# A change to a kernel

A Trainium2 kernel in Tile. Each change is traced through the code before it is run; then its result is given, and at the end why.

## The reference

~~~python
import jax
import jax.numpy as jnp
from jax import lax
import numpy as np
D_MODEL = 1024
BATCH = 1
SEQ = 1024
DEPTH = 1
DEC_BATCH = 8
DEC_SEQ = 4
PAST_LEN = 8192
PAGE_SIZE = 128
N_META = 16
CONV_WIDTH = 3
CONV_DIM = D_MODEL // 2
CONV_GROUPS = 8
RET_HEADS = 8
RET_HEAD_DIM = (D_MODEL // 2) // RET_HEADS
RET_DIM = RET_HEADS * RET_HEAD_DIM
MIX_DIM = CONV_DIM + RET_DIM
IN_COLS = 3 * CONV_DIM + 4 * RET_DIM
D_FF = -(-8 * D_MODEL // (3 * 256)) * 256
CHUNK = 128
ROPE_BASE = 10000.0
EPS = 1e-6
GN_EPS = 1e-5
kernel_name = 'hymba_conv_retnet_step'
def _log_gamma():
    return jnp.asarray(np.log1p(-(2.0 ** (-5.0 - np.arange(RET_HEADS)))), dtype=jnp.float32)
def _rmsnorm(x, g):
    xf = x.astype(jnp.float32)
    y = xf * lax.rsqrt(jnp.mean(xf * xf, axis=-1, keepdims=True) + EPS)
    return (y * g.astype(jnp.float32)).astype(x.dtype)
def _rope(t, pos):
    half = RET_HEAD_DIM // 2
    inv = ROPE_BASE ** (-jnp.arange(half, dtype=jnp.float32) / half)
    ang = pos[:, None] * inv[None, :]
    cos = jnp.cos(ang)[None, :, None, :]
    sin = jnp.sin(ang)[None, :, None, :]
    t1, t2 = t[..., :half], t[..., half:]
    return jnp.concatenate([t1 * cos - t2 * sin, t1 * sin + t2 * cos], axis=-1)
def _retention_block(S, q, k, v, log_gamma):
    L = q.shape[1]
    idx = jnp.arange(L, dtype=jnp.float32)
    diff = idx[:, None] - idx[None, :]
    decay = jnp.where(diff[None] >= 0,
                      jnp.exp(jnp.maximum(diff, 0.0)[None] * log_gamma[:, None, None]), 0.0)
    scores = jnp.einsum('nihd,njhd->nhij', q, k) * decay[None]
    intra = jnp.einsum('nhij,njhe->nihe', scores, v)
    q_decay = jnp.exp((idx + 1.0)[:, None] * log_gamma[None, :])
    cross = jnp.einsum('nihd,nhde->nihe', q * q_decay[None, :, :, None], S)
    k_decay = jnp.exp((L - 1.0 - idx)[:, None] * log_gamma[None, :])
    S_new = (jnp.exp(L * log_gamma)[None, :, None, None] * S
             + jnp.einsum('njhd,njhe->nhde', k * k_decay[None, :, :, None], v))
    return intra + cross, S_new
def _retention(q, k, v, S0, log_gamma):
    N, L, H, D = q.shape
    lead = L % CHUNK
    outs = []
    S = S0
    if lead:
        o, S = _retention_block(S, q[:, :lead], k[:, :lead], v[:, :lead], log_gamma)
        outs.append(o)
    n_chunks = (L - lead) // CHUNK
    if n_chunks:
        def split(t):
            return t[:, lead:].reshape(N, n_chunks, CHUNK, H, D).swapaxes(0, 1)
        def step(S_c, qkv):
            o_c, S_c = _retention_block(S_c, qkv[0], qkv[1], qkv[2], log_gamma)
            return S_c, o_c
        S, o = lax.scan(step, S, (split(q), split(k), split(v)))
        outs.append(o.swapaxes(0, 1).reshape(N, n_chunks * CHUNK, H, D))
    return jnp.concatenate(outs, axis=1), S
def _layer(x, pos, conv_buf, ret_state, log_gamma, norm1_g, w_in, w_conv, ret_norm_g, w_out,
           norm2_g, w_gate, w_up, w_down):
    N, L, _ = x.shape
    xn = _rmsnorm(x, norm1_g)
    z = xn @ w_in
    cuts = [CONV_DIM, 2 * CONV_DIM, 3 * CONV_DIM, 3 * CONV_DIM + RET_DIM,
            3 * CONV_DIM + 2 * RET_DIM, 3 * CONV_DIM + 3 * RET_DIM]
    b_gate, c_gate, h, q, k, v, g = jnp.split(z, cuts, axis=-1)
    u = c_gate * h
    ext = jnp.concatenate([conv_buf.astype(u.dtype), u], axis=1)
    conv = sum(w_conv[j] * ext[:, j:j + L] for j in range(CONV_WIDTH))
    conv_out = b_gate * conv
    new_conv_buf = ext[:, L:]
    qh = _rope(q.astype(jnp.float32).reshape(N, L, RET_HEADS, RET_HEAD_DIM), pos)
    kh = _rope(k.astype(jnp.float32).reshape(N, L, RET_HEADS, RET_HEAD_DIM), pos) * (RET_HEAD_DIM ** -0.5)
    vh = v.astype(jnp.float32).reshape(N, L, RET_HEADS, RET_HEAD_DIM)
    o, S_new = _retention(qh, kh, vh, ret_state.astype(jnp.float32), log_gamma)
    mu = jnp.mean(o, axis=-1, keepdims=True)
    var = jnp.mean(jnp.square(o - mu), axis=-1, keepdims=True)
    o = ((o - mu) * lax.rsqrt(var + GN_EPS)).reshape(N, L, RET_DIM) * ret_norm_g.astype(jnp.float32)
    ret_out = (jax.nn.silu(g.astype(jnp.float32)) * o).astype(x.dtype)
    x = x + jnp.concatenate([conv_out, ret_out], axis=-1) @ w_out
    xn = _rmsnorm(x, norm2_g)
    x = x + (jax.nn.silu(xn @ w_gate) * (xn @ w_up)) @ w_down
    return x, new_conv_buf, S_new.astype(x.dtype)
def setup_inputs(seed: int = 0) -> dict:
    key = jax.random.key(seed)
    ks = jax.random.split(key, 16)
    f32 = jnp.float32
    def nrm(k, shape, scale):
        return jax.random.normal(k, shape, f32) * scale
    return {
        'x_prompt': nrm(ks[0], (BATCH, SEQ, D_MODEL), 1.0),
        'x_sample': nrm(ks[1], (DEC_BATCH, DEC_SEQ, D_MODEL), 1.0),
        'state_conv': nrm(ks[2], (DEPTH, DEC_BATCH, CONV_WIDTH - 1, CONV_DIM), 1.0),
        'state_ret': nrm(ks[3], (DEPTH, DEC_BATCH, RET_HEADS, RET_HEAD_DIM, RET_HEAD_DIM), 1.0),
        'meta_tokens': nrm(ks[4], (N_META, D_MODEL), 1.0),
        'norm1_g': 1.0 + nrm(ks[5], (DEPTH, D_MODEL), 0.02),
        'w_in': nrm(ks[6], (DEPTH, D_MODEL, IN_COLS), D_MODEL ** -0.5),
        'w_conv': nrm(ks[7], (DEPTH, CONV_WIDTH, CONV_DIM), CONV_WIDTH ** -0.5),
        'ret_norm_g': 1.0 + nrm(ks[8], (DEPTH, RET_DIM), 0.02),
        'w_out': nrm(ks[9], (DEPTH, MIX_DIM, D_MODEL), MIX_DIM ** -0.5),
        'norm2_g': 1.0 + nrm(ks[10], (DEPTH, D_MODEL), 0.02),
        'w_gate': nrm(ks[11], (DEPTH, D_MODEL, D_FF), D_MODEL ** -0.5),
        'w_up': nrm(ks[12], (DEPTH, D_MODEL, D_FF), D_MODEL ** -0.5),
        'w_down': nrm(ks[13], (DEPTH, D_FF, D_MODEL), D_FF ** -0.5),
        'final_norm_g': 1.0 + nrm(ks[14], (D_MODEL,), 0.02),
    }
def reference(x_prompt, x_sample, state_conv, state_ret, meta_tokens, norm1_g, w_in, w_conv,
              ret_norm_g, w_out, norm2_g, w_gate, w_up, w_down, final_norm_g):
    log_gamma = _log_gamma()
    n_p = x_prompt.shape[0]
    meta = jnp.broadcast_to(meta_tokens.astype(x_prompt.dtype)[None], (n_p, N_META, D_MODEL))
    xp = jnp.concatenate([meta, x_prompt], axis=1)
    xs = x_sample
    pos_p = jnp.arange(xp.shape[1], dtype=jnp.float32)
    pos_s = PAST_LEN + jnp.arange(xs.shape[1], dtype=jnp.float32)
    conv_p, ret_p, conv_s, ret_s = [], [], [], []
    for l in range(DEPTH):
        params = (norm1_g[l], w_in[l], w_conv[l], ret_norm_g[l], w_out[l], norm2_g[l],
                  w_gate[l], w_up[l], w_down[l])
        zero_conv = jnp.zeros((n_p, CONV_WIDTH - 1, CONV_DIM), xp.dtype)
        zero_ret = jnp.zeros((n_p, RET_HEADS, RET_HEAD_DIM, RET_HEAD_DIM), jnp.float32)
        xp, cb_p, rs_p = _layer(xp, pos_p, zero_conv, zero_ret, log_gamma, *params)
        xs, cb_s, rs_s = _layer(xs, pos_s, state_conv[l], state_ret[l], log_gamma, *params)
        conv_p.append(cb_p)
        ret_p.append(rs_p)
        conv_s.append(cb_s)
        ret_s.append(rs_s)
    y_prompt = _rmsnorm(xp, final_norm_g)[:, N_META:]
    y_sample = _rmsnorm(xs, final_norm_g)
    return (y_prompt, y_sample, jnp.stack(conv_p), jnp.stack(ret_p), jnp.stack(conv_s), jnp.stack(ret_s))
_drawn_inputs = setup_inputs
def setup_inputs(seed=0):
    import zlib
    import numpy as np
    out = dict(_drawn_inputs(seed))
    spreads = {}
    factors = {'ret_norm_g': 8.0, 'norm2_g': 4.756, 'final_norm_g': 2.877}
    for name, (base, spread) in spreads.items():
        noise = np.random.default_rng([zlib.crc32(name.encode()), seed]).standard_normal(out[name].shape)
        drawn = base * np.exp(spread * noise) if base else spread * noise
        out[name] = jnp.asarray(drawn.astype(out[name].dtype))
    for name, factor in factors.items():
        out[name] = (out[name] * factor).astype(out[name].dtype)
    return out
~~~

## The kernel

This version passes the check below. Parts that the changes do not touch are left out, as marked.

~~~python
import contextlib
import numpy as np
import concourse.bass as bass
import concourse.bacc as bacc
import concourse.tile as tile
from concourse import mybir
from concourse.bass_utils import run_bass_kernel_spmd
from concourse.masks import make_identity
F32 = mybir.dt.float32
F32R = mybir.dt.float32r
AF = mybir.ActivationFunctionType
ALU = mybir.AluOpType
AX = mybir.AxisListType
P = 128
DM = 1024
SEQ = 1024
NS = 8
TS = 4
NSAMP = NS * TS
NMETA = 16
NTOK = SEQ + NSAMP
NALL = NTOK + NMETA
PAST = 8192
CW = 3
CD = 512
H = 8
HD = 64
NPAIR = H // 2
KT = DM // P
NFF = 22
EPS = 1e-6
GN_EPS = 1e-5
BASE = 10000.0
META = np.r_[12:16, 0:12]
SETS = 2
SW = 544
WALL = [544, 528]
WTOK = [544, 512]
OFF = [0, 544]
OOFF = [0, 544]
RB = 5 * P
HT = 528
SO = [0, 272]
PO = [240, 512]
NDP = 9
NPL = NFF - 2 * NDP
DBLOCKS = [(0, 2), (2, 4), (4, 6), (6, 9)]
C_CONV_B, C_CONV_C, C_CONV_H, C_Q, C_K, C_V, C_G = 0, 4, 8, 12, 16, 20, 24
def _tables():
    half = HD // 2
    inv = (BASE ** (-np.arange(half) / half)).astype(np.float32)
    pos = np.concatenate([
        NMETA + np.arange(SEQ // 2), np.tile(PAST + np.arange(TS), NS),
# ... lines 54 to 73 left out
    smask[:NSAMP] = scale * np.exp(-(t[:, None, None] + 1) * lg[None, :, None]) * (
        (t[None, None, :] >= t[:, None, None]) & (n[None, None, :] == n[:, None, None]))
    sgam = np.ones((P, H))
    sgam[:NSAMP] = np.exp((t + 1)[:, None] * lg[None, :])
    sgam2 = sgam * sgam / HD
# ... lines 79 to 94 left out
    offs, cols, at = {}, [], 0
    for k, a in parts.items():
        a = np.asarray(a, np.float32).reshape(P, -1)
        offs[k] = (at, a.shape[1])
        cols.append(a)
        at += a.shape[1]
    return (np.ascontiguousarray(cos_t), np.ascontiguousarray(sin_t),
            np.ascontiguousarray(np.concatenate(cols, axis=1)), offs)
def _build(nc, t, offs, ncols):
    with tile.TileContext(nc) as tc:
        _body(nc, tc, t, offs, ncols)
def _body(nc, tc, t, offs, ncols):
    PSUM = bass.MemoryType.PSUM
    V, S, G, T, D = nc.vector, nc.scalar, nc.gpsimd, nc.tensor, nc.sync
    HW = SW // 2
    with contextlib.ExitStack() as ctx:
        cst = ctx.enter_context(tc.tile_pool(name="cst", bufs=1))
        wts = ctx.enter_context(tc.tile_pool(name="wts", bufs=4))
        rows = ctx.enter_context(tc.tile_pool(name="rows", bufs=62))
        acc = ctx.enter_context(tc.tile_pool(name="acc", bufs=3, space=PSUM))
        aux = ctx.enter_context(tc.tile_pool(name="aux", bufs=2, space=PSUM))
        dram = ctx.enter_context(tc.tile_pool(name="dram", bufs=1, space=bass.MemoryType.DRAM))
        def ut(name, dt=F32):
            return rows.tile([P, SW], dt, tag="u", name=name)
        def v2(x, n):
            return x[:, :2 * n].rearrange("p (g n) -> p g n", g=2)
        ident = cst.tile([P, P], F32, name="ident")
        ones = cst.tile([P, P], F32, name="ones")
        V.memset(ones, 1.0)
        gains = cst.tile([P, 3 * KT + 4 + 4 * CW], F32, name="gains")
        g1 = gains[:, 0:KT]
        g2 = gains[:, KT:2 * KT]
        gf = gains[:, 2 * KT:3 * KT]
        rng = gains[:, 3 * KT:3 * KT + 4]
        wcv = gains[:, 3 * KT + 4:]
        def load_w(ap, n):
            raw = wts.tile([P, 512], F32, tag="wraw", name="wraw", bufs=5)
            D.dma_start(raw[:, :n], ap)
            return raw
        def split_u(raw, n):
            hi = wts.tile([P, 512], F32R, tag="whi", name="whi")
            S.activation(hi[:, :n], raw[:, :n], AF.Copy)
            lo = wts.tile([P, 512], F32R, tag="wlo", name="wlo")
            V.tensor_tensor(lo[:, :n], raw[:, :n], hi.bitcast(F32)[:, :n], ALU.subtract)
            return hi, lo
        def split_w(ap, n=1024):
            return [split_u(load_w(ap[:, o:min(n, o + 512)], min(512, n - o)), min(512, n - o))
                    for o in range(0, n, 512)]
        def split_x(src, n, name, gain=None):
            hi, lo = ut(name + "h", F32R), ut(name + "l", F32R)
            if gain is None:
                S.activation(hi[:, :n], src, AF.Copy)
                V.tensor_tensor(lo[:, :n], src, hi.bitcast(F32)[:, :n], ALU.subtract)
            else:
                S.activation(hi[:, :n], src, AF.Copy, scale=gain)
                V.scalar_tensor_tensor(lo[:, :n], src, gain, hi.bitcast(F32)[:, :n], ALU.mult, ALU.subtract)
            return hi, lo
        def bank(name):
            return acc.tile([P, 2, 512], F32, tag="acc", name=name)
        def mm_k(ps, w, k, xk, n, first, last, groups=(0, 1)):
            hi, lo = w[k // 4]
            sl = slice((k % 4) * P, (k % 4 + 1) * P)
            for i, (wt, part) in enumerate(((hi, 0), (hi, 1), (lo, 0))):
                for g in groups:
                    T.matmul(ps[:, g, :n], wt[:, sl], xk[part][:, g * n:(g + 1) * n],
                             start=(first and i == 0), stop=(last and i == 2))
        def proj(w, xs, n, name, fill=None):
            ps = bank(name)
            for k in range(len(xs)):
                mm_k(ps, w, k, xs[k], n, k == 0, k == len(xs) - 1)
                if fill is not None and k % 2 == 1:
                    next(fill, None)
            return ps[:, :, :n]
        def rsqrt(r, a, tmp):
            S.activation(tmp, a, AF.Sqrt)
            V.reciprocal(r, tmp)
            V.scalar_tensor_tensor(tmp, r, -0.5, r, ALU.mult, ALU.mult)
            V.tensor_tensor(tmp, tmp, a, ALU.mult)
            V.scalar_tensor_tensor(r, tmp, 1.5, r, ALU.add, ALU.mult)
        def rms_compact(sets, name):
            blocks = [(i, o, min(P, w - o)) for i, (_, w) in enumerate(sets) for o in range(0, w, P)]
            tot = len(blocks)
            ps = aux.tile([P, 512], F32, tag="aux", name=name + "p")
            a = cst.tile([P, 16], F32, tag="rms", name=name + "a", bufs=6)
            V.memset(a, 1.0)
            for q in range(len(sets[0][0])):
                for i, (c, o, n) in enumerate(blocks):
                    T.matmul(ps[:n, q * tot + i:q * tot + i + 1], sets[c][0][q][:, o:o + n], ones[:, 0:1],
                             start=True, stop=True)
                i = 0
                while i < tot:
                    j, n = i, blocks[i][2]
                    while j < tot and blocks[j][2] == n:
                        j += 1
                    if q == 0:
                        V.tensor_scalar(a[:n, i:j], ps[:n, i:j], 1.0 / DM, EPS, ALU.mult, ALU.add)
                    else:
                        V.scalar_tensor_tensor(a[:n, i:j], ps[:n, q * tot + i:q * tot + j], 1.0 / DM, a[:n, i:j],
                                               ALU.mult, ALU.add)
                    i = j
            r = cst.tile([P, 16], F32, tag="rms", name=name + "r", bufs=6)
            tmp = cst.tile([P, 16], F32, tag="rms", name=name + "t", bufs=6)
            rsqrt(r[:, :tot], a[:, :tot], tmp[:, :tot])
            return r, blocks
        def rms_rows(r, blocks, sets, name, dst):
            tot = len(blocks)
            pt = aux.tile([P, 512], F32, tag="aux", name=name + "q")
            T.transpose(pt[:tot, :P], r[:, :tot], ident)
            rt = cst.tile([16, P], F32, tag="rt", name=name + "rt", bufs=2)
            S.activation(rt[:tot], pt[:tot, :P], AF.Copy)
            dr = dram.tile([1, 16 * P], F32, name=name + "d")
            G.dma_start(dr[0, :tot * P].rearrange("(b p) -> b p", p=P), rt[:tot])
            for c in range(len(sets)):
                at = next(i for i, x in enumerate(blocks) if x[0] == c) * P
                for ap, o, w in dst[c]:
                    G.dma_start(ap, dr[0:1, at + o:at + o + w].broadcast_to([P, w]))
        def w_in(j):
            return split_w(t["w_in"][j])
        with contextlib.ExitStack() as mid_ctx:
            early_ctx = contextlib.ExitStack()
            early = early_ctx.enter_context(tc.tile_pool(name="early", bufs=1))
            xraw = [early.tile([P, NALL], F32, name=f"x{k}") for k in range(KT)]
            raws = [[x[:, OFF[s]:OFF[s] + WALL[s]] for s in range(SETS)] for x in xraw]
            def load_x(k, a=0, b=NALL):
                D.dma_start(xraw[k][:, a:b], t["x"][k * P:(k + 1) * P, a:b])
            def first_w(j):
                raw = [wts.tile([P, 512], F32, tag="wraw", name="wraw", bufs=5) for _ in range(2)]
                hi = [wts.tile([P, 512], F32R, tag="whi", name="whi") for _ in range(2)]
                lo = [wts.tile([P, 512], F32R, tag="wlo", name="wlo") for _ in range(2)]
                def load(a, b):
                    D.dma_start(raw[a // 4][:, (a % 4) * P:(a % 4 + b - a) * P], t["w_in"][j][:, a * P:b * P])
                def split(a, b):
                    sl = slice((a % 4) * P, (a % 4 + b - a) * P)
                    u = a // 4
                    S.activation(hi[u][:, sl], raw[u][:, sl], AF.Copy)
                    V.tensor_tensor(lo[u][:, sl], raw[u][:, sl], hi[u].bitcast(F32)[:, sl], ALU.subtract)
                return list(zip(hi, lo)), load, split
            wparts = ((0, 1), (1, 4), (4, 8))
            w0, l0, s0 = first_w(C_K)
            w1, l1, s1 = first_w(C_K + 1)
            l0(0, 1)
            load_x(0, 0, SW // 2)
            D.dma_start(gains, t["gains"])
            load_x(0, SW // 2, OFF[1])
            l1(0, 1)
            load_x(0, OFF[1], NALL)
            load_x(1)
            l0(1, 4)
            l1(1, 4)
            load_x(2)
            load_x(3)
            l0(4, 8)
            l1(4, 8)
            for k in range(4, KT):
                load_x(k)
            make_identity(nc, ident)
            xn = [[None] * KT for _ in range(SETS)]
            ss = [ut("ss") for _ in range(SETS)]
            first = [(w0, 0, bank("pk00")), (w0, 1, bank("pk01")), (w1, 0, bank("pk10"))]
            for k in range(KT):
                for a, b in wparts:
                    if k == a:
                        s0(a, b)
                        if a > 0:
                            s1(a, b)
                for s in range(SETS):
                    if k == 0 and s == 0:
                        h = SW // 2
                        hi, lo = ut("xnh", F32R), ut("xnl", F32R)
                        for c in (slice(0, h), slice(h, SW)):
                            S.activation(hi[:, c], raws[0][0][:, c], AF.Copy, scale=g1[:, 0:1])
                            V.scalar_tensor_tensor(lo[:, c], raws[0][0][:, c], g1[:, 0:1], hi.bitcast(F32)[:, c],
                                                   ALU.mult, ALU.subtract)
                        xn[0][0] = (hi, lo)
                        s1(0, 1)
                        continue
                    xn[s][k] = split_x(raws[k][s], WALL[s], "xn", g1[:, k:k + 1])
                for w, s, ps in first:
                    mm_k(ps, w, k, xn[s][k], WALL[s] // 2, k == 0, k == KT - 1)
            def stage(ps, s):
                n = WALL[s] // 2
                st = ut("stg")
                S.activation(v2(st, n), ps, AF.Copy)
                return v2(st, n)
# ... lines 279 to 282 left out
            for k in range(KT):
                for s in range(SETS):
                    n = WALL[s]
                    if k == 0:
                        S.activation(ss[s][:, :n], raws[k][s], AF.Square)
                    else:
                        S.activation(raws[k][s], raws[k][s], AF.Square)
                        V.tensor_tensor(ss[s][:, :n], ss[s][:, :n], raws[k][s], ALU.add)
            def rotate(ps, n):
                rot = ut("rot")
                for qd in range(4):
                    sw = qd ^ 1
                    S.activation(v2(rot[qd * 32:(qd + 1) * 32], n), ps[sw * 32:(sw + 1) * 32], AF.Copy)
                return rot
# ... lines 297 to 300 left out
            nsets = [([ss[s]], WALL[s]) for s in range(SETS)]
            rc, blocks = rms_compact(nsets, "n1")
            rstd = [ut("rstd") for _ in range(SETS)]
            w = w_in(C_K + 3)
            for s in range(SETS):
                staged.append(stage(proj(w, xn[s], nall[s], "pk3"), s))
                if s == 0:
                    rms_rows(rc, blocks, nsets, "n1", [[(rstd[s][:, :WALL[s]], 0, WALL[s])] for s in range(SETS)])
            cosr, sinr = [], []
            for s in range(SETS):
# ... lines 311 to 320 left out
            mid = mid_ctx.enter_context(tc.tile_pool(name="mid", bufs=1))
            tab = mid.tile([P, ncols], F32, name="tab")
            G.dma_start(tab, t["tab"])
            def tb(name):
                o, n = offs[name]
                return tab[:, o:o + n]
            def rope(ps, s, n, name):
                rot = rotate(ps, n)
                o = ut(name)
                V.tensor_tensor(v2(o, n), ps, v2(cosr[s], n), ALU.mult)
                V.tensor_tensor(rot[:, :2 * n], rot[:, :2 * n], sinr[s][:, :2 * n], ALU.mult)
                V.tensor_tensor(o[:, :2 * n], o[:, :2 * n], rot[:, :2 * n], ALU.add)
                return o
            kT = []
            vt = [mid.tile([P, 4, 512], F32, name=f"v{s}") for s in range(SETS)]
            vs = mid.tile([NSAMP, 512], F32, name="vs")
            vm = mid.tile([NMETA, 512], F32, name="vm")
            def v_rows(vT, j, s):
                pt = aux.tile([P, 4, P], F32, tag="aux", name="pvt")
                for b in range(4):
                    T.transpose(pt[:, b, :], vT[:, b * P:(b + 1) * P], ident)
                S.activation(vt[s][:, :, j * P:(j + 1) * P], pt, AF.Copy)
                ex, ne = (vs, NSAMP) if s == 0 else (vm, NMETA)
                pe = aux.tile([P, P], F32, tag="aux", name="pve")
                T.transpose(pe[:ne], vT[:, 512:512 + ne], ident)
                S.activation(ex[:, j * P:(j + 1) * P], pe[:ne], AF.Copy)
# ... lines 347 to 365 left out
            SC = slice(512, 544)
            state = mid.tile([P, NPAIR, P], F32, name="state")
            G.memset(state, 0.0)
            def group_norm(po, np_, gname, g2name):
                mu = mid.tile([P, H], F32, tag="gn", name="mu", bufs=8)
                V.tensor_reduce(mu[:np_], po[:np_], AX.X, ALU.add)
                V.tensor_scalar(mu[:np_], mu[:np_], -1.0 / HD, None, ALU.mult)
                d = mid.tile([P, H, HD], F32, tag="gd", name="d", bufs=2)
                V.tensor_tensor(d[:np_], po[:np_], mu[:np_].unsqueeze(2).broadcast_to([np_, H, HD]), ALU.add)
                sq = mid.tile([P, H, HD], F32, tag="gs", name="sq", bufs=1)
                S.activation(sq[:np_], d[:np_], AF.Square)
                a = mid.tile([P, H], F32, tag="gn", name="va", bufs=8)
                V.tensor_reduce(a[:np_], sq[:np_], AX.X, ALU.add)
                V.tensor_tensor(a[:np_], a[:np_], tb(g2name)[:np_], ALU.mult)
                V.tensor_scalar(a[:np_], a[:np_], GN_EPS, None, ALU.add)
                r = mid.tile([P, H], F32, tag="gn", name="gr", bufs=8)
                tmp = mid.tile([P, H], F32, tag="gn", name="gt", bufs=8)
# ... lines 383 to 386 left out
            def finish_norm(d, np_, dst):
                pt = aux.tile([P, 4, P], F32, tag="aux", name="pot")
                df = d.rearrange("p h e -> p (h e)")
                for j in range(4):
                    T.transpose(pt[:, j, :np_], df[:np_, j * P:(j + 1) * P], ident[:np_, :np_])
                for j in range(4):
                    S.activation(dst(j), pt[:, j, :np_], AF.Copy)
            def meta_and_samples():
                pk = aux.tile([P, 512], F32, tag="aux", name="pkm")
                for j in range(4):
                    T.transpose(pk[:NMETA, j * P:(j + 1) * P], kT[j][1][:, 512:528], ident)
                kmd = mid.tile([P, H, HD], F32, tag="kd", name="kmd", bufs=2)
# ... lines 399 to 401 left out
                ps = aux.tile([P, NPAIR, P], F32, tag="aux", name="ps0")
                kf = kmd.rearrange("p h d -> p (h d)")
                for j in range(4):
                    T.matmul(ps[:, j, :], kf[:NMETA, j * P:(j + 1) * P], vm[:, j * P:(j + 1) * P],
                             start=True, stop=True)
                for hh in range(2):
                    sl = slice(hh * HD, (hh + 1) * HD)
                    V.tensor_copy(state[sl, :, sl], ps[sl, :, sl])
                pk = aux.tile([P, 512], F32, tag="aux", name="pks")
# ... lines 411 to 415 left out
                for p in range(2):
                    kk = mid.tile([P, H, HD], F32, tag="kd", name=f"kdx{p}", bufs=2)
# ... lines 418 to 429 left out
                psc = [aux.tile([P, NPAIR, NSAMP], F32, tag="aux", name="pss") for _ in range(2)]
                for j in range(4):
                    for hh in range(2):
                        sl = slice(hh * HD, (hh + 1) * HD)
                        T.matmul(psc[hh][:NSAMP, j, :], kT[j][0][sl, SC], qT[j][0][sl, SC], start=True, stop=True)
                for hh in range(2):
                    pm = mid.tile([P, NPAIR, NSAMP], F32, tag="p", name="pms", bufs=2)
# ... lines 437 to 448 left out
                for hh in range(2):
                    x = mid.tile([P, NS // 2, NPAIR, NSAMP], F32, tag="gd", name="qx", bufs=2)
                    for p in range(2):
                        sl = slice(p * HD, (p + 1) * HD)
                        src = qs if hh == p else qw
                        V.tensor_tensor(x[sl], src[sl].unsqueeze(1).broadcast_to([HD, NS // 2, NPAIR, NSAMP]),
                                        qsel[sl].unsqueeze(2).broadcast_to([HD, NS // 2, NPAIR, NSAMP]), ALU.mult)
                    qx.append(x)
                yield
                po = aux.tile([P, H, HD], F32, tag="aux", name="pos")
                for h in range(H):
# ... lines 460 to 462 left out
                    T.matmul(po[:NSAMP, h, :], pms[h % 2][:NSAMP, h // 2, :], vs[:, h * HD:(h + 1) * HD],
                             start=False, stop=True)
                    if h == 3:
                        yield
                yield
                d = group_norm(po, NSAMP, "sgam", "sgam2")
                for h2 in range(4):
                    pn = aux.tile([P, 2, 256], F32, tag="aux", name="psn")
                    for a in range(2):
# ... lines 472 to 475 left out
                        for n2 in range(4):
                            V.tensor_scalar(kv[:NSAMP, P + n2 * HD:P + (n2 + 1) * HD], vs[:, h * HD:(h + 1) * HD],
                                            tb("nsel")[:NSAMP, n2:n2 + 1], None, ALU.mult)
                        T.matmul(pn[:, a, :], kv[:NSAMP, :P], kv[:NSAMP, P:P + 256], start=True, stop=True)
                    for a in range(2):
                        h = 2 * h2 + a
                        V.scalar_tensor_tensor(sst[h], sst[h], tb("g4")[:, h:h + 1], pn[:, a, :], ALU.mult, ALU.add)
                        G.dma_start(t["o_sret"][h], sst[h])
                    yield
                finish_norm(d, NSAMP, lambda j: qT[j][0][:, SC])
                yield
            def retention():
                mk = tb("mask").rearrange("p (h i) -> p h i", h=H)
                prev = None
                for r in range(SEQ // P):
                    c, b = r // 4, r % 4
                    cols = slice(b * P, (b + 1) * P)
                    psc = [aux.tile([P, 4, P], F32, tag="aux", name="psc") for _ in range(2)]
                    for j in range(4):
                        for hh in range(2):
                            sl = slice(hh * HD, (hh + 1) * HD)
                            T.matmul(psc[hh][:, j, :], kT[j][c][sl, cols], qT[j][c][sl, cols], start=True, stop=True)
                    pms = []
                    for hh in range(2):
                        pm = mid.tile([P, 4, P], F32, tag="p", name="pm", bufs=2)
# ... lines 501 to 503 left out
                    pk = aux.tile([P, H, HD], F32, tag="aux", name="pk")
                    for j in range(4):
                        T.transpose(pk.rearrange("p h d -> p (h d)")[:, j * P:(j + 1) * P], kT[j][c][:, cols], ident)
                    kd = mid.tile([P, H, HD], F32, tag="kd", name="kd", bufs=2)
                    V.tensor_tensor(kd, pk, tb("kdec").unsqueeze(2).broadcast_to([P, H, HD]), ALU.mult)
                    yield
                    po = aux.tile([P, H, HD], F32, tag="aux", name="po")
                    pof = po.rearrange("p h e -> p (h e)")
                    for j in range(4):
                        T.matmul(pof[:, j * P:(j + 1) * P], qT[j][c][:, cols], state[:, j, :], start=True, stop=False)
                        for hh in range(2):
                            h = 2 * j + hh
# ... lines 516 to 521 left out
                    pst = aux.tile([P, NPAIR, P], F32, tag="aux", name="pst")
                    for j in range(4):
                        T.matmul(pst[:, j, :], kdf[:, j * P:(j + 1) * P], vt[c][:, b, j * P:(j + 1) * P],
                                 start=True, stop=True)
                    V.tensor_tensor(state, state, tb("g128").unsqueeze(2).broadcast_to([P, NPAIR, P]), ALU.mult)
                    for hh in range(2):
                        sl = slice(hh * HD, (hh + 1) * HD)
                        V.tensor_tensor(state[sl, :, sl], state[sl, :, sl], pst[sl, :, sl], ALU.add)
                    d = group_norm(po, P, "gam", "gam2")
                    yield
# ... lines 532 to 539 left out
            cst_out = mid.tile([P, 4, 2 + 2 * NS], F32, name="cst_out")
            stc = mid.tile([P, 4, 2 * NS], F32, name="stc")
            G.dma_start(stc, t["sconv"])
            def attention():
                yield from meta_and_samples()
                yield from retention()
            fill = attention()
            WCH = [544, 516]
            nch = [w // 2 for w in WCH]
            def conv(f):
# ... lines 550 to 560 left out
                for s in range(SETS):
                    ps = proj(w, xn[s], nch[s], "ph", fill)
                    u = mid.tile([P, 2 + SW], F32, tag="cu", name="cu", bufs=2)
# ... lines 564 to 567 left out
                sx = mid.tile([P, NS, 2 + TS], F32, tag="sx", name="sx", bufs=1)
# ... lines 569 to 573 left out
                for s in range(SETS):
                    x = ut("cv")
                    S.activation(x[:, :512], us[s][:, 0:512], AF.Copy, scale=wcv[:, 3 * f:3 * f + 1])
                    for i in (1, 2):
                        V.scalar_tensor_tensor(x[:, :512], us[s][:, i:i + 512], wcv[:, 3 * f + i:3 * f + i + 1],
                                               x[:, :512], ALU.mult, ALU.add)
                    if s == 0:
                        cs = x[:, SC].rearrange("p (n t) -> p n t", n=NS)
                        S.activation(cs, sx[:, :, 0:4], AF.Copy, scale=wcv[:, 3 * f:3 * f + 1])
                        for i in (1, 2):
                            V.scalar_tensor_tensor(cs, sx[:, :, i:i + 4], wcv[:, 3 * f + i:3 * f + i + 1], cs,
                                                   ALU.mult, ALU.add)
                    V.tensor_tensor(x[:, :WTOK[s]], x[:, :WTOK[s]], rstd[s][:, :WTOK[s]], ALU.mult)
                    cv.append(x)
# ... lines 588 to 600 left out
        late = late_ctx.enter_context(tc.tile_pool(name="late", bufs=1))
        def gg(name):
            return late.tile([P, SW], F32, tag="gg", name=name, bufs=9)
        def tt(name):
            return late.tile([P, HW], F32, tag="tt", name=name, bufs=4)
# ... lines 606 to 619 left out
        x1d = dram.tile([KT, 2, P, HT], F32, name="x1d")
        hd = dram.tile([NDP, 7, 2, P, HT], F32, name="hd")
        hp = dram.tile([NPL, 2, 2, P, HT], F32, name="hp")
        rstd2 = [late.tile([P, HT], F32, tag="r2", name="rstd2", bufs=2) for _ in range(2)]
        comb = [[None] * 4 for _ in range(SETS)]
        def build(s, src, name):
            n = ntok[s]
            x = rows.tile([P, 2, HW], F32R, tag="u", name=name)
            S.activation(x[:, 0, :n], src, AF.Copy)
            V.tensor_tensor(x[:, 1, :n], src, x.bitcast(F32)[:, 0, :n], ALU.subtract)
            return x
        sums2 = []
        def norm2(s):
            n = ntok[s]
            st = [([sums2[s]], WTOK[s])]
            r, bl = rms_compact(st, f"n2{s}")
            yield
            rms_rows(r, bl, st, f"n2{s}",
                     [[(rstd2[g][:, SO[s]:SO[s] + n], g * n, n) for g in range(2)]])
            yield
        for s in range(SETS):
            n = ntok[s]
            ss2 = late.tile([P, SW], F32, tag="rr", name="ss2", bufs=2)
            half = None
            for m in range(KT):
                x = gg("x1")
                D.dma_start(x[:, :2 * n], t["x"][m * P:(m + 1) * P, OFF[s]:OFF[s] + 2 * n])
                ps = proj(split_w(t["w_out"][m]), mix[s], n, "po")
                if s == 1 and m in (1, 2):
                    if m == 1:
                        n2g = norm2(0)
                    next(n2g)
                V.tensor_tensor(v2(x, n), ps, v2(x, n), ALU.add)
                for g in range(2):
                    G.dma_start(x1d[m, g, :, SO[s]:SO[s] + n], x[:, g * n:(g + 1) * n])
                xg = gg("xg")
                S.activation(xg[:, :2 * n], x[:, :2 * n], AF.Copy, scale=g2[:, m:m + 1])
                if m % 2 == 0:
# ... lines 658 to 661 left out
                    half = xg
                else:
                    c["b21"] = build(s, xg[:, :n], "b21")
                    t2, t3, t4 = tt("t2"), tt("t3"), tt("t4")
# ... lines 666 to 673 left out
                if m == 0:
                    S.activation(ss2[:, :2 * n], x[:, :2 * n], AF.Square)
                else:
                    q = gg("sq")
                    S.activation(q[:, :2 * n], x[:, :2 * n], AF.Square)
                    V.tensor_tensor(ss2[:, :2 * n], ss2[:, :2 * n], q[:, :2 * n], ALU.add)
            sums2.append(ss2)
        def cols(ps):
            return ps.rearrange("p a b -> p (a b)")[:, PO[0]:PO[0] + HT]
        def strassen(pool, a11, a21, a22, a12, n, kt, rhs, name, on):
            def total(nm, a, b):
                x = pool.tile([P, 512], F32, tag="ws", name=nm, bufs=4 if n > 384 else 2)
                V.tensor_tensor(x[:, :n], a[:, :n], b[:, :n], ALU.add)
                return x
            y, z, u = bank(name + "y"), bank(name + "z"), bank(name + "w")
            def product(ps, w, key, first):
                hi, lo = split_u(w, n)
                for s in range(SETS):
                    out = ps.rearrange("p a b -> p (a b)")[:, PO[s]:PO[s] + ntok[s]]
                    for k in range(kt):
                        sl = slice(k * P, (k + 1) * P)
                        for i, (wt, part) in enumerate(((hi, 0), (hi, 1), (lo, 0))):
                            T.matmul(out, wt[:, sl], rhs(s, k, key, part), start=(first and k == 0 and i == 0),
                                     stop=(k == kt - 1 and i == 2), skip_group_check=not first)
            product(y, a11, "b11", True)
            on("y1", cols(y))
            s3 = total("s3", a11, a21)
            product(z, s3, "t3", True)
            on("z1", cols(z))
            s1 = total("s1", a21, a22)
            s2 = total("s2", s1, a11)
            product(y, s2, "t2", False)
            on("y2", cols(y))
            product(u, a12, "b21", True)
            on("w1", cols(u))
            product(y, s1, "t1", False)
# ... lines 710 to 715 left out
        def to_hd(dst, src, name):
            hi, lo = ut(name + "h", F32R), ut(name + "l", F32R)
            S.activation(hi[:, :HT], src, AF.Copy)
            V.tensor_tensor(lo[:, :HT], src, hi.bitcast(F32)[:, :HT], ALU.subtract)
            G.dma_start(dst[0], hi.bitcast(F32)[:, :HT])
            G.dma_start(dst[1], lo.bitcast(F32)[:, :HT])
        def td(name):
            return late.tile([P, HT], F32, tag="td", name=name, bufs=3)
# ... lines 724 to 747 left out
        def spill_plain(i, b0, b1):
            for g, b in enumerate((b0, b1)):
                to_hd(hp[i, g], b[:, :HT], "h")
                yield
        def up_rhs(s, k, key, part):
            return comb[s][k][key][:, part, :ntok[s]]
        KEYS = ("b11", "t3", "t2", "b21", "t1", "t4", "b22")
        def pull(src, name, dt=F32R):
            x = ut(name, dt)
            D.dma_start(x.bitcast(F32)[:, :HT], src)
            return x
        parts = {}
        def pull_block(b):
            p0, p1 = DBLOCKS[b]
            hs = parts[b] = {}
            for i, key in enumerate(KEYS):
                hs[key] = []
                for p in range(p0, p1):
                    hs[key].append([])
                    for part in range(2):
                        hs[key][-1].append(pull(hd[p, i, part], "h" + key))
                        yield
        def pull_plain():
            hs = parts["plain"] = []
            for i in range(NPL):
                hs.append([])
                for g in range(2):
                    hs[-1].append([])
                    for part in range(2):
                        hs[-1][-1].append(pull(hp[i, g, part], "hp"))
                        yield
        def advance(gen, n):
            for _ in range(n):
                next(gen, None)
# ... lines 782 to 786 left out
        for f in range(NFF):
# ... lines 788 to 799 left out
            def on(step, ps):
# ... lines 801 to 804 left out
                elif step == "y2":
                    S.activation(up[0][:, :HT], ps, AF.Copy)
                elif step == "w1":
                    V.tensor_tensor(gt[0][:, :HT], ps, gt[0][:, :HT], ALU.add)
                elif step == "y3":
                    V.tensor_tensor(up[1][:, :HT], ps, up[1][:, :HT], ALU.add)
                elif step == "z2":
                    V.tensor_tensor(up[0][:, :HT], ps, up[0][:, :HT], ALU.add)
                else:
                    V.tensor_tensor(gt[1][:, :HT], ps, rstd2[1], ALU.mult)
                if f == 0 and step in ("y2", "w1"):
                    next(n2g)
                next(pending, None)
                advance(ahead, 4)
            strassen(late, a11, a21, a22, a12, 512, 4, up_rhs, "b", on)
            for g in range(2):
                x, y = gt[g][:, :HT], up[g][:, :HT]
                if g == 0:
                    V.tensor_tensor(x, x, rstd2[0], ALU.mult)
                S.activation(x, x, AF.Silu)
                V.tensor_tensor(y, y, rstd2[g], ALU.mult)
                V.scalar_tensor_tensor(y, y, -1.0, x, ALU.mult, ALU.mult)
            for _ in pending:
                pass
            if f >= 2 * NDP:
                pending = spill_plain(f - 2 * NDP, *up)
            elif f % 2 == 0:
                held = up
            else:
                pending = spill(f // 2, *held, *up)
        for _ in pending:
            pass
        late_ctx.close()
        fin = ctx.enter_context(tc.tile_pool(name="fin", bufs=1))
        def tf(name):
            return fin.tile([P, HW], F32, tag="tt", name=name, bufs=5)
        for bi, (p0, p1) in enumerate(DBLOCKS):
            nk = p1 - p0
            for _ in ahead:
                pass
            hs = parts[bi]
            if bi + 1 < len(DBLOCKS):
                ahead = pull_block(bi + 1)
                step_n = (DBLOCKS[bi + 1][1] - DBLOCKS[bi + 1][0] + 1) // 2
            else:
                ahead, step_n = pull_plain(), 1
            def dn_rhs(s, k, key, part):
                return hs[key][k][part][:, SO[s]:SO[s] + ntok[s]]
            for m in range(0, KT, 2):
                w = nk * P
                at = 2 * p0 * P
                a11, a21 = (load_w(t["w_down"][m + i][:, at:at + w], w) for i in range(2))
                a22, a12 = (load_w(t["w_down"][m + i][:, at + w:at + 2 * w], w) for i in (1, 0))
                if bi == 0 and m > 0:
                    for i in range(2):
                        for g in range(2):
                            x1[m + i][g] = fin.tile([P, HT], F32, name=f"x1_{m + i}_{g}")
                            D.dma_start(x1[m + i][g], x1d[m + i, g])
                def on(step, ps):
                    i, g = {"y1": (0, 0), "z1": (1, 1), "y2": (1, 0), "w1": (0, 0), "y3": (1, 1), "z2": (1, 0),
                            "y4": (0, 1)}[step]
                    x = x1[m + i][g]
                    V.tensor_tensor(x, x, ps, ALU.subtract if i else ALU.add)
                    advance(ahead, step_n)
                strassen(fin, a11, a21, a22, a12, w, nk, dn_rhs, "d", on)
        for _ in ahead:
            pass
        hs = parts["plain"]
        wd = []
        for m in range(KT):
            raw = load_w(t["w_down"][m][:, 2 * NDP * P:], 512)
            wd.append(split_x(raw, 512, "wd"))
        yo = t["o_y"].rearrange("(m p) n -> p m n", p=P)
        def finish(s, g, ss3, q):
            n = ntok[s]
            oc = slice(OOFF[s] + g * n, OOFF[s] + (g + 1) * n)
            r, blocks = rms_compact([([ss3, q], n)], "n3")
            yield
            pb = aux.tile([P, 512], F32, tag="aux", name="n3b")
            for i, (_, o, w) in enumerate(blocks):
                T.matmul(pb[:, o:o + w], r[:w, i:i + 1].broadcast_to([w, P]), ident[:w, :w], start=True, stop=True)
            for m in range(0, KT, 2):
                yt = fin.tile([P, SW], F32, tag="yt", name="yt", bufs=2)
                y2 = v2(yt, n)
                for i in range(2):
                    V.tensor_tensor(y2[:, i, :], x1[m + i][g][:, SO[s]:SO[s] + n], pb[:, :n], ALU.mult)
                D.dma_start(yo[:, m:m + 2, oc], y2)
                yield
        tail = iter(())
        for s in range(SETS):
            for g in range(2):
                n = ntok[s]
                ss3 = tf("ss3")
                for m in range(KT):
                    ps = bank("pd3")
                    hi, lo = wd[m]
                    for k in range(NPL):
                        sl = slice(k * P, (k + 1) * P)
                        for i, (wt, part) in enumerate(((hi, 0), (hi, 1), (lo, 0))):
                            T.matmul(ps[:, 0, :n], wt[:, sl], hs[k][g][part][:, SO[s]:SO[s] + n],
                                     start=(k == 0 and i == 0), stop=(k == NPL - 1 and i == 2))
                    if 1 <= m <= 6:
                        next(tail, None)
                    x = x1[m][g][:, SO[s]:SO[s] + n]
                    V.tensor_tensor(x, ps[:, 0, :n], x, ALU.add)
                    if m == 0:
                        S.activation(ss3[:, :n], x, AF.Square)
                    else:
                        q = tf("sq3")
                        S.activation(q[:, :n], x, AF.Square)
                        if m < KT - 1:
                            V.tensor_tensor(ss3[:, :n], ss3[:, :n], q[:, :n], ALU.add)
                    S.activation(x, x, AF.Copy, scale=gf[:, m:m + 1])
                tail = finish(s, g, ss3, q)
        for _ in tail:
            pass
def _host(inp):
    f = {k: np.asarray(v) for k, v in inp.items()}
    a = {}
    xp = f["x_prompt"].reshape(SEQ, DM)
    a["x"] = np.ascontiguousarray(np.concatenate(
        [xp[:SEQ // 2], f["x_sample"].reshape(NSAMP, DM), xp[SEQ // 2:], f["meta_tokens"][META]], axis=0).T)
    def tiles(w, n):
        return np.ascontiguousarray(
            w.reshape(w.shape[0] // P, P, n, P).transpose(2, 1, 0, 3).reshape(n, P, w.shape[0]))
    a["w_in"] = tiles(f["w_in"][0], 28)
    a["w_out"] = tiles(f["w_out"][0], KT)
    order = [0, 2, 4, 6, 1, 3, 5, 7]
    for name in ("w_gate", "w_up"):
        w = f[name][0].reshape(KT, P, NFF * P)[order].reshape(DM, NFF * P)
        a[name] = tiles(w, NFF)
    order = [2 * p + i for p0, p1 in DBLOCKS for i in range(2) for p in range(p0, p1)] + list(range(2 * NDP, NFF))
    a["w_down"] = tiles(f["w_down"][0].reshape(NFF, P, DM)[order].reshape(NFF * P, DM), KT)
    def cols(v):
        return v.reshape(-1, P).T
    a["gains"] = np.ascontiguousarray(np.concatenate(
        [cols(f["norm1_g"][0]), cols(f["norm2_g"][0]), cols(f["final_norm_g"]), cols(f["ret_norm_g"][0]),
         f["w_conv"][0].reshape(CW, 4, P).transpose(2, 1, 0).reshape(P, 4 * CW)], axis=1))
    a["sconv"] = np.ascontiguousarray(
        f["state_conv"][0].reshape(NS, 2, 4, P).transpose(3, 2, 0, 1).reshape(P, 4, 2 * NS))
    a["sret"] = np.ascontiguousarray(
        f["state_ret"][0].reshape(NS // 2, 2, H, HD, HD).transpose(2, 1, 3, 0, 4).reshape(H, P, 4 * HD))
    return a
def _trace(arrays, offs, ncols):
    nc = bacc.Bacc("TRN2", target_bir_lowering=False, num_devices=1)
    t = {k: nc.dram_tensor(k, v.shape, F32, kind="ExternalInput").ap() for k, v in arrays.items()}
    for name, shape in (("o_y", (DM, NTOK)), ("o_sconv", (P, 4, 2 + 2 * NS)), ("o_pret", (2, HD, NPAIR, HD)),
                        ("o_sret", (H, P, 4 * HD))):
        t[name] = nc.dram_tensor(name, shape, F32, kind="ExternalOutput").ap()
    _build(nc, t, offs, ncols)
    return nc
def kernel(**inputs):
    arrays = _host(inputs)
    arrays["cos"], arrays["sin"], arrays["tab"], offs = _tables()
    nc = _trace(arrays, offs, arrays["tab"].shape[1])
    res = run_bass_kernel_spmd(nc, [arrays], core_ids=[0]).results[0]
    y = np.asarray(res["o_y"])
    h = SEQ // 2
    yp = np.concatenate([y[:, :h].T, y[:, h + NSAMP:].T], axis=0).reshape(1, SEQ, DM)
    ys = np.ascontiguousarray(y[:, h:h + NSAMP].T).reshape(NS, TS, DM)
    sc = np.asarray(res["o_sconv"]).transpose(1, 0, 2).reshape(CD, 2 + 2 * NS)
    scp = np.ascontiguousarray(sc[:, :2].T).reshape(1, 1, 2, CD)
    scs = np.ascontiguousarray(sc[:, 2:].reshape(CD, NS, 2).transpose(1, 2, 0)).reshape(1, NS, 2, CD)
    pr = np.asarray(res["o_pret"]).transpose(2, 0, 1, 3)
    prp = np.ascontiguousarray(pr).reshape(1, 1, H, HD, HD)
# ... lines 970 to 973 left out
~~~

## The check

Each version is built for the chip and then run in the instruction-level simulator with its race detector on. The run must end, and the outputs must be finite and agree with the reference within bounds. A version can fail by a data race, a semaphore race, a deadlock, NaN or inf, wrong values, a read of memory that it has not written, or a refusal by the build. The simulator fills memory that was never written with NaN and refuses most reads of bytes that still belong to an earlier tile. Tile gives a tile its slot at its first write; tiles of one tag take their slots in the order in which the code first writes them, while other ready work may be reordered; a deadlock over slots is found when the kernel is built. The race detector takes semaphore waits and drains, with what follows from them, as order. Queue order serves between TensorE's matmuls and transposes, except in the row-tile case below; on another engine it does not order a compute instruction's write after an earlier compute instruction's read, whatever the distance. It also counts as data races, when nothing orders them, two engines on one PSUM bank and 32-partition quadrant, reads included; two matmuls from different row tiles of one tiling mode into one bank and quadrant; and two Pool instructions in which different Q7 cores both read or both write the same 16 partitions, the cores being counted from each operand's start partition. A wait on an engine's compute instruction covers its earlier compute instructions. Most reads of SBUF or PSUM bytes last written under another tensor's name are refused, padding included.

## Change 1, to the kernel above

~~~diff
--- before.py
+++ after.py
@@ -177,10 +177,12 @@
             ps = aux.tile([P, 512], F32, tag="aux", name=name + "p")
             a = cst.tile([P, 16], F32, tag="rms", name=name + "a", bufs=6)
             V.memset(a, 1.0)
-            for q in range(len(sets[0][0])):
+            nq = len(sets[0][0])
+            for q in range(nq):
                 for i, (c, o, n) in enumerate(blocks):
                     T.matmul(ps[:n, q * tot + i:q * tot + i + 1], sets[c][0][q][:, o:o + n], ones[:, 0:1],
                              start=True, stop=True)
+            for q in range(nq):
                 i = 0
                 while i < tot:
                     j, n = i, blocks[i][2]
@@ -884,7 +886,7 @@
             for i, (_, o, w) in enumerate(blocks):
                 T.matmul(pb[:, o:o + w], r[:w, i:i + 1].broadcast_to([w, P]), ident[:w, :w], start=True, stop=True)
             for m in range(0, KT, 2):
-                yt = fin.tile([P, SW], F32, tag="yt", name="yt", bufs=2)
+                yt = fin.tile([P, SW], F32, tag="yt", name="yt", bufs=4)
                 y2 = v2(yt, n)
                 for i in range(2):
                     V.tensor_tensor(y2[:, i, :], x1[m + i][g][:, SO[s]:SO[s] + n], pb[:, :n], ALU.mult)
~~~

### Trace

1. Hunk one, in `rms_compact`: the loop over `q` becomes two loops. The first issues every `T.matmul` into `ps` (tag "aux", one bank), columns `q * tot + i`; the second does the DVE folds from `ps` into `a` (tag "rms"). `nq` is new. Hunk two, in `finish`: tag "yt" of pool `fin`, [128, 544] fp32, goes from two slots to four.

2. `nq` per call. "n1" passes `[ss[s]]`, so `nq` is 1; `norm2` passes `[sums2[s]]`, also 1. With one trip each, the order there is unchanged. Only "n3" passes `[ss3, q]`, so `nq` is 2. The Python name `q` inside `rms_compact` is local and does not touch the one in the main body.

3. "n3" by hand. For s=0, `ntok` is 272: blocks 128, 128, 16, `tot` 3. The q=0 matmuls write columns 0, 1, 2, the last on 16 rows; the q=1 matmuls write columns 3, 4, 5. For s=1, n is 256: `tot` 2, columns 0-1 and 2-3. All lie far inside 512 columns, and no column is written twice.

4. Do the q=1 matmuls, each `start=True`, destroy the unread q=0 sums? The Trainium skill's PSUM page says `first_mm` clears the written bits over the bank and the written quadrants, while the data stay. No group here needs a second matmul: each has `start=True, stop=True` and K=128. So columns 0 to 2 keep their finished sums until DVE reads them. Already for one `q` several such matmuls ran into the bank before a read. The sums survive.

5. Fold by hand, s=0. At q=0, i=0: n=128, j=2, `a[:128, 0:2]` is written by `tensor_scalar`; then i=2: n=16, `a[:16, 2:3]`. At q=1, `ps[:128, 3:5]` is added to `a[:128, 0:2]`, then `ps[:16, 5:6]` to `a[:16, 2:3]`. Rows 16 and up of column 2 hold 1.0 from `V.memset(a, 1.0)`, so `rsqrt` over `a[:, :tot]` reads only written values. EPS enters once, at q=0. The result equals the old one.

6. Could PE and DVE meet in this bank? Formerly the q=1 matmuls had to wait for the q=0 folds; now every matmul precedes every fold in code order. Tile derives a dependency from each fold to its writers and serialises same-bank pairs of two engines within a tensor. TensorE writes come from one full-height row tile, in order. The folds on `a` are read-after-write on DVE, for which Tile also emits the wait. Ordered.

7. Slots around the new order. `ss3` and the last `q` are tag "tt" with five slots. The matmuls on them run when `next(tail, None)` is called at m=1 of the next group, after that group's `ss3` was first written at m=0. That leaves three live tiles of five, as before; reading `q` earlier than the fold cannot lengthen its life. The "aux" sequence, `ps` then `pb`, is the same. No wait on a slot is added.

8. Tag "yt": four per `finish`, four `finish` calls, sixteen tiles in rotation. `V.tensor_tensor` fills `y2[:, i, :]` for i=0 and 1, that is 2n columns (544 or 512), and `D.dma_start(yo[:, m:m + 2, oc], y2)` reads just those. More slots only delay reuse.

9. Space, in bytes per partition during `fin`. `cst`: 512 + 512 + 160 + 384 + 1024 = 2592. `wts`: 10240 + 8192 + 8192 = 26624. `rows`: 62 × 2176 = 134912. `fin`: "tt" 5 × 1088 = 5440; "ws" 2 × 2048 = 4096 (n is 256 or 384); `x1_*` for m=2..7, 12 × 2112 = 25344; "yt" 4 × 2176 = 8704; together 43584. The sum is 207712.

10. The `x1` count in step 9 needs checking: `if bi == 0 and m > 0` covers m=2, 4, 6, hence rows 2 to 7, 12 tiles, which is right. Where rows 0 and 1 live is left out. If in `fin` or `cst`, 8448 more gives 216160, above about 208 KiB; the old total would then be 211808, which fits. So their home decides.

11. Printed `late` tags give 19584 + 4352 + 4224 + 4352 + 6336 + 8192 = 47040, with the base 211168. Rows 0 and 1 in `cst` would have overflowed that phase, and `fin` opens only after `late_ctx.close()`, whereas their loads must be written in unprinted lines before the `f` loop ends or between the printed ones. No unprinted line stands between `late_ctx.close()` and their use, so `fin` cannot hold them; `rows` remains. The total stays 207712, about 5,100 under.

12. Forecast: the arithmetic is unchanged and the larger "yt" fits. The riskiest access is the DVE read of columns 0 to 2 after the q=1 matmuls, closed by `start=True, stop=True` on disjoint columns. A pass is expected, with unprinted allocations the remaining doubt.

Verdict before the run: it passes the check (chance of passing: 90 in 100).

### Result

The version passed the check. It also gave the right result on a Trainium2 chip.

## Why change 1 passed

A near version gave wrong values:

~~~text
output 0 (1, 1024, 1024): relative error 1.391e+00 (under 2e-2 is asked for); farthest at (0, 773, 654): 38.7028923034668 for 12.547061920166016
output 1 (8, 4, 1024): relative error 1.578e-06 (under 2e-2 is asked for); farthest at (4, 2, 106): -0.6329723596572876 for -0.632992148399353
output 2 (1, 1, 2, 512): relative error 6.111e-07 (under 2e-2 is asked for); farthest at (0, 0, 0, 169): -1.0558931827545166 for -1.0558974742889404
output 3 (1, 1, 8, 64, 64): relative error 5.910e-07 (under 2e-2 is asked for); farthest at (0, 0, 7, 17, 56): -5.205750465393066 for -5.205739974975586
[cut]
~~~

From that version to this one:

~~~diff
--- before.py
+++ after.py
@@ -181,13 +181,18 @@
             for q in range(nq):
                 for i, (c, o, n) in enumerate(blocks):
-                    T.matmul(ps[:n, i:i + 1], sets[c][0][q][:, o:o + n], ones[:, 0:1],
-                             start=(q == 0), stop=(q == nq - 1), skip_group_check=nq > 1)
-            i = 0
-            while i < tot:
-                j, n = i, blocks[i][2]
-                while j < tot and blocks[j][2] == n:
-                    j += 1
-                V.tensor_scalar(a[:n, i:j], ps[:n, i:j], 1.0 / DM, EPS, ALU.mult, ALU.add)
-                i = j
+                    T.matmul(ps[:n, q * tot + i:q * tot + i + 1], sets[c][0][q][:, o:o + n], ones[:, 0:1],
+                             start=True, stop=True)
+            for q in range(nq):
+                i = 0
+                while i < tot:
+                    j, n = i, blocks[i][2]
+                    while j < tot and blocks[j][2] == n:
+                        j += 1
+                    if q == 0:
+                        V.tensor_scalar(a[:n, i:j], ps[:n, i:j], 1.0 / DM, EPS, ALU.mult, ALU.add)
+                    else:
+                        V.scalar_tensor_tensor(a[:n, i:j], ps[:n, q * tot + i:q * tot + j], 1.0 / DM, a[:n, i:j],
+                                               ALU.mult, ALU.add)
+                    i = j
             r = cst.tile([P, 16], F32, tag="rms", name=name + "r", bufs=6)
             tmp = cst.tile([P, 16], F32, tag="rms", name=name + "t", bufs=6)
~~~

The place most likely to break is the bank `ps` of "n3", where two addends per column (`ss3` and the last `q`) are in flight. It holds because each matmul has its own column `q * tot + i`, is complete with `start=True, stop=True`, and DVE adds the two parts in `a`. Nothing accumulates in PSUM, so a start that clears bits loses no data.

The near version put both addends into column `i` with `start=(q == 0)`. The deciding rule is the Trainium skill's PSUM page: a start clears the written bits of the whole bank in the quadrants written, not only of its column. For s=1 (two blocks of 128) the start of column 1 clears column 0's bits, so the q=1 matmul overwrites column 0 and `ss3` is lost. `skip_group_check=nq > 1` likely kept the simulator quiet.

The message fits. Prompt token 773 is set 1, g=1, local 5, in block 0: 38.70 against 12.55, too large. Sample tokens sit at local 240 to 271 of s=0, g=1: rows 112 to 127 of block 1, whose quadrant the 16-row third start does not touch, and the third block itself. Both accumulate, so output 1 is right. The near version on a chip: not run.

The trace in hindsight. The forecast was right. Step 4 decided it: a start clears bits and keeps data, and no group needs a second matmul; step 5's recount of the folds completes it. Step 7 is false in part: "run when `next(tail, None)` is called at m=1 of the next group" holds for three groups only; the fourth has no next group and is drained by the closing `for _ in tail`. There only two "tt" tiles are live, so the slot finding stands. Steps 9 to 11 recount correctly (207712, 211168, 216160), but placing x1 rows 0 and 1 in `rows` rests on left-out lines, by elimination. The pass settles that four "yt" slots fit.

To carry over. When partial sums of several columns share one PSUM bank, check whether any column's start falls between another column's first and last matmul in the same quadrants; separate complete columns added on DVE avoid the loss.
